# A change to a kernel

A Trainium2 kernel in raw Bass. Each change is traced through the code before it is run; then its result is given, and at the end why.

## The inputs

From the reference program:

~~~python
D_MODEL = 1024
BATCH = 1
SEQ = 256
DEPTH = 2
CHUNK = 64
HEAD_DIM = 64
ROT_DIM = HEAD_DIM // 4
ROPE_THETA = 500000.0
N_HEADS_A = 6
N_HEADS_B = 5
N_HEADS_C = 5
WIDTH_A = N_HEADS_A * HEAD_DIM
WIDTH_B = N_HEADS_B * HEAD_DIM
WIDTH_C = N_HEADS_C * HEAD_DIM
MIX_WIDTH = WIDTH_A + WIDTH_B + WIDTH_C
IDX_HEADS = 8
IDX_DIM = 64
TOPK_MAX = 256
PREV_CHUNKS = 8
BAND = (PREV_CHUNKS + 1) * CHUNK
REL_CLIP = 128
Q_BLOCK = 128
N_BRANCH = 3
FFN_HIDDEN = -(-8 * D_MODEL // (3 * 256)) * 256
RMS_EPS = 1e-6
FORGET_BIAS_LO = 2.0
FORGET_BIAS_HI = 6.0
SPLIT_SIZES = (WIDTH_A, WIDTH_A, WIDTH_A, IDX_HEADS * IDX_DIM, IDX_DIM, IDX_HEADS,
               3 * WIDTH_B, 3 * WIDTH_C, N_HEADS_C, N_BRANCH * D_MODEL)
IN_WIDTH = sum(SPLIT_SIZES)
N_MIXERS = 2
MOBA_HEADS = 16
MOBA_BLOCK = 256
MOBA_TOPK = 3
MOBA_Q_CHUNK = 32
DIL_GROUPS = ((128, 1), (512, 4), (2048, 16))
DIL_HEADS_PER_GROUP = 4
DIL_HEADS = DIL_HEADS_PER_GROUP * len(DIL_GROUPS)
DIL_BLOCK = 128
def setup_inputs(seed=0):
    out = dict(first_inputs(seed))
    for name, value in second_inputs(seed + 1).items():
        if name != "x":
            out[name + "_2"] = value
    return out
def setup_inputs(seed=0):
    import zlib
    import numpy as np
    out = dict(_drawn_inputs(seed))
    spreads = {}
    factors = {'ada_b': 3.32, 'norm1_g': 3.155}
    for name, (base, spread) in spreads.items():
        noise = np.random.default_rng([zlib.crc32(name.encode()), seed]).standard_normal(out[name].shape)
        drawn = base * np.exp(spread * noise) if base else spread * noise
        out[name] = __import__('jax').numpy.asarray(drawn.astype(out[name].dtype))
    for name, factor in factors.items():
        out[name] = (out[name] * factor).astype(out[name].dtype)
    return out
~~~

## The kernel

This version passes the check below. Parts that the changes do not touch are left out, as marked.

~~~python
from contextlib import ExitStack
import numpy as np
import concourse.bass as bass
from concourse import mybir
F32 = mybir.dt.float32
F32R = mybir.dt.float32r
I32 = mybir.dt.int32
ALU = mybir.AluOpType
ACT = mybir.ActivationFunctionType
AX_X = mybir.AxisListType.X
P = 128
S = 256
NT = S // P
D = 1024
KT = D // P
CW = 512
DEPTH = 2
DH = 64
# ... lines 19 to 27 left out
RMS_EPS, LN_EPS = 1e-6, 1e-5
# ... lines 29 to 43 left out
IN_W = GATE + 3 * D
N_PROJ = -(-PROJ_W // CW)
N_GATE = 3 * D // CW
PROJ_SRC = (0, QB, QB + 5 * DH, QB + 10 * DH, QB + 15 * DH, QB + 20 * DH, QB + 25 * DH, FC, PROJ_W)
PROJ_DST = (0, QB, KB, VB, QC, KC, VC, FC)
def proj_pieces(j):
    out = []
    for a, b, d in zip(PROJ_SRC, PROJ_SRC[1:], PROJ_DST):
# ... lines 52 to 57 left out
        else:
            out.append([lo - j * CW, d, hi - lo])
# ... lines 60 to 63 left out
FIRST_BANK = {(0, 2): 0, (0, 0): 1, (0, 3): 0, (0, 1): 1}
ADA_HOME = (("gates",) * 8 + ("mod",) * 2 + ("masks",) * 2, ("masks",) * 6 + ("gates",) * 4 + ("masks",) * 2)
NH = 5
NV = 5
UNIT_K = 2
SPLIT = 4
BRANCHES = ((0, "C"), (1, "C"), (0, "B"), (0, "A"), (1, "B"), (1, "A"))
BRANCH_K = {"A": (0, (0, 1, 2)), "B": (3, (0, 1, 2)), "C": (5, (3, 4, 5))}
BRANCH_TURNS = {21: 0, 23: 1, 24: 2, 25: 3}
def constants():
# ... lines 74 to 80 stand in the diff
    parts += [("causal", np.where(d >= 0, 0.0, NEG))]
    parts += [("band", np.where(k // CHUNK <= (P + p) // CHUNK, 0.0, NEG))]
    parts.append(("tri", np.where(P + p <= np.arange(3 * P)[None, :], 1 / SCALE, 0.0)))
    inv2 = (1.0 / (np.float32(10000.0) ** (np.arange(0, DH, 2, dtype=np.float32) / np.float32(DH)))).astype(np.float32)
    for t in range(NT):
        ang = ((t * P + p).astype(np.float32) * inv2[None]).astype(np.float32).astype(np.float64)
        parts.append((f"cc{t}", np.concatenate([np.cos(ang), np.cos(ang)], 1)))
        parts.append((f"ss{t}", np.concatenate([-np.sin(ang), np.sin(ang)], 1)))
    for g, (window, dil) in enumerate(DIL):
        parts.append((f"dil{g}", np.where((d >= 0) & (d <= window) & (d % dil == 0), 0.0, NEG)))
    at, cols = {}, 0
    for name, a in parts:
        at[name] = (cols, cols + a.shape[1])
        cols += a.shape[1]
    return np.concatenate([a for _, a in parts], 1).astype(np.float32), at
class Signal:
    def __init__(self, sem, name, book):
        self.sem, self.name, self.known, self.new = sem, name, book[0], book[1]
        self.count = 0
    def mark(self, event):
        self.count += 1
        self.new[self.name, event] = self.count
        return 1
    def at(self, event):
        return self.known[self.name, event] if self.known else 1
def plan():
    chunks, stream = [], []
    count = {"w": 0, "ada": 0, "vec": 0}
    pair = [0]
    def chunk(key, src, row0, ktiles, col0, ncols, steps=None):
        c = dict(key=key, kind="gemm", pair=pair[0] % 2, ncols=ncols, units=[])
        pair[0] += 1
        for k0 in range(0, ktiles, UNIT_K):
            n = min(UNIT_K, ktiles - k0)
            u = dict(kind="w", index=count["w"], n=n, ncols=ncols, src=(src, row0 + k0 * P, n, col0, ncols))
            u["tiles"] = [[(k0 + i, i)] for i in range(n)] if steps is None else steps[k0 // UNIT_K]
            count["w"] += 1
            c["units"].append(u)
        chunks.append(c)
# ... lines 120 to 124 left out
    def ada(l, c):
        units = []
        for i in range(KT // UNIT_K):
            units.append(dict(kind="ada", index=count["ada"], l=l, c=c, i=i))
            count["ada"] += 1
        return dict(key=("ada", l, c), kind="ada", units=units, bank=FIRST_BANK.get((l, c), c % 2))
    def norm1_g(l, half):
        return vec(("norm1_g", l, half), ("norm1_g", l), half * CW)
    def ada_vecs(l, c):
        vs = [vec(("ada_b", l, c), ("ada_b", l), c * CW)]
        if c in (2, 3):
            vs.append(norm1_g(l, c - 2))
        if c in (8, 9):
            vs.append(vec(("norm2_g", l, c - 8), ("norm2_g", l), (c - 8) * CW))
        return vs
    def put(c, vec_args=None):
        stream.extend(c["units"][:-1])
        if vec_args:
            stream.append(vec(*vec_args))
        stream.append(c["units"][-1])
    def phase(parts, adas, summed=True, lead=0, tail=0):
        units = [(l, c, n) for l, c in adas for n in range(KT // UNIT_K)]
        made = {}
        total = sum(-(-args[3] // UNIT_K) for _, args in parts) - lead - tail
        seen = sent = 0
        for vec_args, args in parts:
# ... lines 151 to 174 left out
    for l in range(DEPTH):
        parts = []
# ... lines 177 to 189 left out
        parts = []
# ... lines 191 to 203 left out
        parts = []
# ... lines 205 to 213 left out
        for cc in range(1 if l + 1 < DEPTH else 0, D // CW):
            put(chunk(("ffo", l, cc), ("w_ffn_out", l), 0, FFN // P, cc * CW, CW))
    stream.extend(vec(("final_g", h), ("final_g",), h * CW) for h in range(2))
    for i in range(2):
        heads = (MOBA_H, DIL_H)[i]
        w = 3 * heads * DH
        for j in range(-(-w // CW)):
            n = min(CW, w - j * CW)
            put(chunk(("qkv", i, j), (("moba_w_qkv", "dil_w_qkv")[i],), 0, KT, j * CW, n))
# ... lines 223 to 225 left out
        for j in range(DFF // CW):
            put(chunk(("mi", i, j), ("mlp_w_in", i), 0, KT, j * CW, CW))
# ... lines 228 to 232 left out
    for kind in ("ada", "w"):
# ... lines 234 to 236 left out
    for c in chunks:
        place = c["pair"] if c["kind"] == "gemm" else ("ada", c["bank"])
        c["before"] = last.get(place)
        last[place] = c["key"]
# ... lines 241 to 254 left out
def program(nc, ctx, dram, out, cat, book):
# ... lines 256 to 263 left out
    ada_ring = [i for i in ring if i["kind"] == "ada"]
    first_homes = ("rows",) * NPR + ("gates",) * NG + ("upper",) * NU
    def home_of(u):
        n = ada_ring.index(u)
        return first_homes[n] if n < len(first_homes) else ADA_HOME[u["l"]][u["c"]]
    for home, size in (("gates", NG), ("masks", NC), ("mod", 1), ("rows", NPR), ("upper", NU)):
# ... lines 270 to 277 left out
    def place(name, shape, dt=F32, at=None):
        size = int(np.prod(shape[1:])) * 4
        offset = plan_at[0] if at is None else at
        if at is None:
            plan_at[0] += -(-size // 32) * 32
        top.append(offset + size)
        t = nc.alloc_sbuf_tensor_at(name, list(shape), dt, offset=offset)
# ... lines 285 to 291 stand in the diff
    VEC, _ = place("row_vectors", [P, NV, CW])
    PROJ, union = place("proj_rows", [P, NT, PROJ_W])
    GATES, gates_at = place("gate_rows", [P, NT, 3 * D])
    ADA_G, _ = place("ada_units", [P, NG, UNIT_K, CW], at=gates_at)
    ADA_P, _ = place("ada_units_3", [P, NPR, UNIT_K, CW], at=union)
    assert NPR * UNIT_K * CW <= NT * PROJ_W
    AT, _ = place("turned_wide", [P, DFF // P, 2, S], F32R, at=union)
    TG, _ = place("ffn_tanh", [P, 2, NT, CW], at=union + FFN // P * 2 * S * 4)
# ... lines 300 to 305 stand in the diff
    def in_mod(name, shape):
        t, at = place(name, shape, at=free_at[0])
        free_at[0] = at + -(-int(np.prod(shape[1:])) * 4 // 32) * 32
        assert free_at[0] <= mod_at + 2 * D * 4
        return t
    QKT = in_mod("qk_turned", [P, 2, 2 * S])
    KIT = in_mod("idx_keys_turned", [P, S])
    IDX = in_mod("idx_scores", [P, 3 * P])
    KEY2 = IDX[:, 0:NT * P].rearrange("p (t n) -> p t n", t=NT)
    QKV, _ = place("qkv_rows", [P, NT, 3 * D], at=union)
    RTMP, _ = place("rotary_tmp", [P, 2, CW], at=union + DFF // P * 2 * S * 4)
    QKV_END = union + NT * 3 * D * 4
    QKT2, _ = place("qk_turned_2", [P, 3, 2 * S], at=QKV_END)
    PT2, _ = place("probs_turned_2", [P, 3, 3 * P], at=QKV_END + 3 * 2 * S * 4)
    plan_at[0] = -(-max(top) // 64) * 64
    SM, _ = place("scores", [P, 3, 3 * P])
    PT, pt_at = place("probs_turned", [P, 2, 3 * P])
    MB, mb_at = place("bias_masks", [P, HB, S])
    CM, cm_at = place("forget_masks", [P, HC, 3 * P])
    BT, _ = place("branch_turned", [P, 6, 2, S], F32R, at=mb_at)
    assert mb_at + 6 * 2 * S * 4 <= cm_at + HC * 3 * P * 4
    ADA_M, _ = place("ada_units_2", [P, NC, UNIT_K, CW], at=pt_at)
    assert pt_at + NC * UNIT_K * CW * 4 <= cm_at + HC * 3 * P * 4
    n_early, n_const = cat["inv"][1], cat["dil0"][0]
    CON, _ = place("constants", [P, n_const])
    DILM, _ = place("dilated_masks", [P, 3, S], at=cm_at)
    SMALL, _ = place("small", [P, 420])
    SQ = SM[:, :, :].rearrange("p a b -> p (a b)")[:, 0:NT * CW].rearrange("p (t n) -> p t n", t=NT)
    POS, _ = place("positions_int", [P, NT], I32)
    RB, _ = place("rel_rows", [DEPTH * HB, 2 * REL + 1], at=cm_at)
    RE, _ = place("rel_extended", [DEPTH * HB, 3 * P], at=cm_at + 2048)
    assert max(top) <= nc.sbuf_usable_end, (max(top), nc.sbuf_usable_end)
    scratch = nc.dram_tensor("rel_scratch", [DEPTH * HB, 3 * P], F32)
    def con(name):
        a, b = cat[name]
        return CON[:, a:b]
# ... lines 342 to 346 left out
    COND, CT = small(KT), small(KT)
# ... lines 348 to 352 left out
    SHIFT = ZN[:, 0:KT]
    MV, RSTD, NMR = small(4), small(2), small(2)
    BANK = [ctx.enter_context(nc.psum_tensor(f"bank{i}", [P, CW], F32)) for i in range(8)]
    SB_ = (4, 5)
    TQ, TP = 6, 7
    ONE = dict(score=1, turn=3, weigh=3, qk=QKT, pt=PT, n_pt=2, n_qk=2, sb=(SB_,), tp=(TP,), act_copies=False)
    TWO = dict(score=3, turn=5, weigh=7, qk=QKT2, pt=PT2, n_pt=3, n_qk=3, sb=(SB_, (0, 2)), tp=(TP, 3, 1), act_copies=True)
# ... lines 360 to 369 left out
    ada_in = {"gates": [sem(f"ada_in{i}") for i in range(NG)], "masks": [sem(f"ada_in_2_{i}") for i in range(NC)],
              "rows": [sem(f"ada_in_3_{i}") for i in range(NPR)], "upper": [sem(f"ada_in_4_{i}") for i in range(NU)],
              "mod": [sem("ada_in_5")]}
    vec_in = [sem(f"vec_in{i}") for i in range(NV)]
    x_in, c_in, pos_in, const_in, rel_in = (sem(n) for n in ("x_in", "c_in", "pos_in", "const_in", "rel_in"))
# ... lines 375 to 383 left out
    product = signal("product")
    drained = signal("drained")
    turned = signal("turned")
    turned_hi = signal("turned_hi")
    turned_lo = signal("turned_lo")
    rows = signal("rows")
# ... lines 390 to 406 left out
    def tile_rows(src):
        name, *ix = src
        a = dram[name]
        return a[ix[0]] if ix else (a[0] if len(a.shape) == 3 else a)
    def raw_ready(e, u):
        e.wait_ge(raw_in[u["slot"]], 16 * (u["turn"] + 1))
    def ada_raw(u):
# ... lines 414 to 419 stand in the diff
        v = vec_of[name]
        e.wait_ge(vec_in[v["index"] % NV], 16 * (v["index"] // NV + 1))
        return VEC[:, v["index"] % NV, 0:v["ncols"]]
    vectors = [i for i in stream if i["kind"] == "vec"]
    last_unit = {c["key"]: c["units"][-1]["index"] for c in chunks if c["kind"] == "gemm"}
    def freed_by(vec):
        what, *ix = vec["name"]
        if what == "norm1_g" and ix[0] == 0:
            return gained, ix[1]
        if what in ("norm1_g", "norm2_g"):
            return drained, ("ada", ix[0], ix[1] + (2 if what == "norm1_g" else 8))
        if what in ("ada_b", "b_in", "b_gate"):
            return drained, ({"ada_b": "ada", "b_in": "proj", "b_gate": "gate"}[what], *ix)
# ... lines 433 to 435 left out
    def _(sp):
        sp.dma_start(COND, dram["c"].rearrange("b (p k) -> (b p) k", p=P)).then_inc(c_in, 16)
        sp.dma_start(CON[:, 0:n_early], dram["constants"][:, 0:n_early]).then_inc(const_in, 16)
        for item in stream:
# ... lines 440 to 454 left out
            if item["kind"] == "ada":
# ... lines 456 to 464 left out
                src = dram["ada_w"][l].rearrange("(p k) n -> p k n", p=P)[:, i * UNIT_K:(i + 1) * UNIT_K, c * CW:(c + 1) * CW]
# ... lines 466 to 475 left out
        for t in range(NT):
            if t == 0:
                sp.wait_ge(rows.sem, rows.at(("h", ("end2", 1), 0, 1)))
# ... lines 479 to 483 left out
    def _(pool):
        def gain_rows(half):
            pool.wait_ge(x_in, 16)
            g = vec_ready(pool, ("norm1_g", 0, half))
            cols = slice(half * CW, (half + 1) * CW)
            for t in range(NT):
                ins = pool.tensor_tensor(O[:, t, cols], X[:, t, cols], g, ALU.mult)
# ... lines 491 to 493 left out
        def modulation_sum(u):
            pool.wait_ge(ada_in["mod"][0], 16 * (u["turn"] + 1))
            total = MOD[:, u["c"] * CW:(u["c"] + 1) * CW]
            for k in range(UNIT_K):
                kt = u["i"] * UNIT_K + k
                part = ada_raw(u)[:, k, :]
                ins = pool.tensor_scalar(part if kt else total, part, COND[:, kt:kt + 1], None, ALU.mult)
                if kt:
                    ins.then_inc(pool_chain.sem, pool_chain.mark(("scaled", u["c"], kt)))
                    pool.wait_ge(pool_chain.sem, pool_chain.at(("scaled", u["c"], kt)))
                    ins = pool.tensor_tensor(total, total, part, ALU.add)
                if k < UNIT_K - 1:
                    ins.then_inc(pool_chain.sem, pool_chain.mark(("added", u["c"], kt)))
                    pool.wait_ge(pool_chain.sem, pool_chain.at(("added", u["c"], kt)))
            ins.then_inc(ada_pooled.sem, ada_pooled.mark(u["index"]))
            pool.wait_ge(ada_pooled.sem, ada_pooled.at(u["index"]))
        pool.memset(FIRST[32:64, CW:2 * CW], 0.0).then_inc(cleared.sem, cleared.mark("shift"))
        pool.memset(FIRST[32:64, 2 * CW:4 * CW], 1.0 / 32).then_inc(cleared.sem, cleared.mark("ones"))
        pool.wait_ge(cleared.sem, cleared.at("ones"))
        gain_rows(0)
        pool.wait_ge(rows.sem, rows.at("cond"))
        for u in (i for i in ring if i["kind"] == "w"):
# ... lines 516 to 519 left out
            for b in range(n):
                pool.tensor_tensor(LO[:, s, b, 0:w], RAW[:, u["slot"], b, 0:w], HI_[:, s, b, 0:w].bitcast(F32),
                                   ALU.subtract).then_inc(lo_ready.sem, lo_ready.mark((u["index"], b)))
# ... lines 523 to 525 left out
    def _(pe):
# ... lines 527 to 535 left out
                pe.wait_ge(drained.sem, drained.at(c["before"]))
        def unit(c, i, A, tiles=range(NT), between=None):
            u = c["units"][i]
            if i == 0 and tiles[0] == 0 and c["before"] is not None:
# ... lines 540 to 556 left out
            elif i == len(c["units"]) - 1:
                ins.then_inc(product.sem, product.mark(("first tile", c["key"])))
# ... lines 559 to 569 left out
        def turn_tile(tag, src, n, ready):
# ... lines 571 to 575 left out
            for j in range(4):
                ins = pe.transpose(BANK[(TQ, TP)[n % 2]][:, j * P:(j + 1) * P],
                                   src[:, t, (4 * half + j) * P:(4 * half + j + 1) * P], con("ident"))
            ins.then_inc(turned.sem, turned.mark((tag, "tile", n)))
# ... lines 580 to 586 left out
                    turn_tile(tag, src, i, ready)
            for i in range(SPLIT):
                pe.wait_ge(turned_lo.sem, turned_lo.at((tag, "tile", 2 + i // 2)))
                unit(c, i, A, (1,))
        def ada_sum(c):
            _, l, n = c["key"]
            if c["before"] is not None and c["before"][1:] not in FIRST_BANK:
# ... lines 594 to 600 stand in the diff
                c = todo.pop(0)
                if c["kind"] == "ada":
                    ada_sum(c)
                else:
                    for i in range(len(c["units"])):
                        unit(c, i, A)
        def turn(tag, src, groups, n, ready, ntiles=KT):
# ... lines 608 to 612 left out
            for t in range(NT):
                for j in range(min(2, ntiles - 2 * g)):
                    ins = pe.transpose(BANK[(TQ, TP)[n % 2]][:, (j * NT + t) * P:(j * NT + t + 1) * P],
                                       src[:, t, (2 * g + j) * P:(2 * g + j + 1) * P], con("ident"))
            ins.then_inc(turned.sem, turned.mark((tag, g)))
        def sums():
            while todo and todo[0]["kind"] == "ada":
                ada_sum(todo.pop(0))
        def turn_and_start(tag, src, ready, A, ntiles=KT, turned_before=0, between=None):
# ... lines 622 to 631 left out
        def wide(tag, n, name, following):
# ... lines 633 to 635 left out
            for i in range(len(c["units"])):
                if i == 2 * last - 2:
                    turn_ffn(pe, turned, turned_lo, rows, drained, tag, last, width, BANK, TQ, TP, O, con)
# ... lines 639 to 642 left out
        def attention(tag, heads, src, weave, pipe):
# ... lines 644 to 656 left out
            def turn_head(h):
                if real(h):
# ... lines 659 to 662 left out
                    for at, cols in ((0, slice(S, S + P)), (P, slice(0, P)), (2 * P, slice(P, S))):
                        ins = pe.transpose(bank[:, at:at + P], SM[:, h % N_SM, cols], con("ident"))
                    ins.then_inc(p_in_psum.sem, p_in_psum.mark((tag, h)))
            for k in range(len(heads) + pipe["weigh"]):
                h = k - pipe["score"]
                if 0 <= h < len(heads) and h % 2 == 0:
# ... lines 669 to 673 left out
                    if h == 0 and heads[0]["kind"] == "I":
                        pe.wait_ge(drained.sem, drained.at(("ada", tag, (7, 9)[tag])))
# ... lines 676 to 684 left out
                if k < len(heads) and k % 2 == 0:
# ... lines 686 to 694 left out
                    for what, at in (("q", 0), ("k", S))[:2 if with_k else 1]:
                        for t in range(NT):
                            cols = KEY2[:, t, :] if one[what] == two[what] else src[:, t, one[what]:one[what] + 2 * DH]
                            ins = pe.transpose(BANK[TQ][:, at + t * P:at + (t + 1) * P], cols, con("ident"))
# ... lines 699 to 704 left out
                    weigh_head(k - pipe["weigh"])
                    weave(k)
                    turn_head(k - pipe["turn"])
        def x_rows(i):
            def ready(t, half):
                if t == 0:
                    return rows, ("h", "final" if i == 0 else ("end2", 0), 0, half)
# ... lines 712 to 731 stand in the diff
            n2_rows = lambda t, half, l=l: (rows, ("h", ("n2", l), t, half))
            if l == 0:
                tag = ("n1", l)
                c0, c1 = todo.pop(0), todo.pop(0)
                ready = lambda g: (rows, ("h", ("n1", 0), g // 2))
                turn(tag, O, range(4), 0, ready)
                turn(tag, O, range(4), 1, ready)
                pe.wait_ge(ada_used.sem, ada_used.at(shift0["units"][-1]["index"]))
                shift_sum(0, BANK[1])
                for i in (0, 1):
                    pe.wait_ge(turned_lo.sem, turned_lo.at((tag, i)))
                    unit(c0, i, HT)
                ada_sum(scale1)
                unit(c1, 0, HT)
                turn(tag, O, range(4), 2, ready)
                turn(tag, O, range(4), 3, ready)
                unit(c1, 1, HT)
                pe.wait_ge(ada_used.sem, ada_used.at(shift1["units"][-1]["index"]))
                shift_sum(1, BANK[SB_[1]])
                for c in (c0, c1):
                    for i in (2, 3):
                        pe.wait_ge(turned_lo.sem, turned_lo.at((tag, i)))
                        unit(c, i, HT)
            else:
                beginning(("n1", l), O, n1_rows, HT)
            gemms(HT, until=("proj",))
            heads = heads_one()
            pe.wait_ge(drained.sem, drained.at(("proj", l, N_PROJ - 1)))
            def weave(k, l=l):
# ... lines 761 to 764 left out
                if k < 4 * N_GATE:
                    unit(by_key["gate", l, k // 4], k % 4, HT)
# ... lines 767 to 769 left out
            def turn_heads(l, n):
# ... lines 771 to 773 left out
                for m, kt in enumerate(((6, 7), (4, 5), (3,), (0, 1), (2,))[n]):
                    for t in range(NT):
                        ins = pe.transpose(BANK[TQ][:, (m * NT + t) * P:(m * NT + t + 1) * P], O[:, t, kt * P:(kt + 1) * P], con("ident"))
                ins.then_inc(turned.sem, turned.mark((("o", l), n)))
            def branch_unit(l, cc, b, u):
                pe.wait_ge(turned_lo.sem, turned_lo.at((("o", l), {"C": (1, 0), "B": (2, 1), "A": (3, 4)}[b][u])))
                unit(by_key["branch", l, cc, b], u, HT if b == "A" else BT)
            def forget_products(l, c):
                if c == 0:
                    pe.wait_ge(rows.sem, rows.at(("logf", l)))
                    pe.wait_ge(late_const_in, 16)
                    lf = LF.rearrange("p (t h) -> p t h", t=NT)
                    pe.matmul(BANK[TP][:, 0:HC], con("tri")[:, P:2 * P], lf[:, 0, :], start=True, stop=True)
                    pe.matmul(BANK[TP][:, HC:2 * HC], con("tri")[:, S:3 * P], lf[:, 0, :], start=True, stop=False)
                    pe.matmul(BANK[TP][:, HC:2 * HC], con("tri")[:, P:S], lf[:, 1, :], start=False, stop=True)\
                        .then_inc(forget.sem, forget.mark((l, "cols")))
                    return
                pe.wait_ge(rows.sem, rows.at(("forget cols", l) if c == 1 else ("forget mask", l, c - 2)))
                pe.matmul(BANK[TP][:, 0:S], LF[:, c - 1:c].to_broadcast([P, P]), con("tri")[:, P:3 * P], start=True, stop=False)
                pe.matmul(BANK[TP][:, 0:S], LF[:, HC + c - 1:HC + c].to_broadcast([P, P]), con("tri")[:, 0:S], start=False, stop=True)\
# ... lines 794 to 813 left out
            for j in range(n_ff):
                if j < n_ff:
                    for what in ("ffg", "ffu"):
# ... lines 817 to 822 left out
                        if what == "ffg" and j:
                            turn_ffn(pe, turned, turned_lo, rows, drained, ("a", l), j - 1, min(CW, FFN - (j - 1) * CW) // P, BANK, TQ, TP, O, con)
            wide(("a", l), n_ff, "ffo", (("n1", 1), O, n1_rows) if l + 1 < DEPTH else (("x", 0), X, x_rows(0)))
        for i in range(2):
# ... lines 827 to 836 left out
            for j in range(DFF // CW):
                if j:
# ... lines 839 to 841 left out
                    turn_ffn(pe, turned, turned_lo, rows, drained, ("a2", i), j - 1, CW // P, BANK, TQ, TP, O, con)
            wide(("a2", i), DFF // CW, "mo", (("x", 1), X, x_rows(1)) if i == 0 else None)
        assert not todo
    def product_ready(e, key):
        c = by_key[key]
        if c["kind"] == "ada":
            e.wait_ge(product.sem, product.at(key))
# ... lines 849 to 856 left out
    def tile_ready(e, key, t):
        if t == 0:
            e.wait_ge(product.sem, product.at(("first tile", key)))
# ... lines 860 to 863 left out
    def _(act):
# ... lines 865 to 876 left out
        def prep_chunk(key, ahead=NH):
            prep(last_unit[key] + 1 + ahead)
        def turn_hi(tag, A, ntiles=KT, order=None, part=slice(None)):
            for m, g in list(enumerate(order or range(-(-ntiles // 2))))[part]:
                n = min(2, ntiles - 2 * g)
                act.wait_ge(turned.sem, turned.at((tag, g)))
                act.activation(A[:, 2 * g:2 * g + n, 0, :], BANK[(TQ, TP)[m % 2]][:, 0:n * S].rearrange("p (k s) -> p k s", k=n),
                               ACT.Copy).then_inc(turned_hi.sem, turned_hi.mark((tag, g)))
        def first_hi(half):
            act.wait_ge(rows.sem, rows.at(("shift", half)))
            for g in (2 * half, 2 * half + 1):
                act.wait_ge(turned.sem, turned.at((("n1", 0), g)))
# ... lines 889 to 892 left out
        def turn_hi_ffn(tag, j, n):
            for t in range(NT):
                act.wait_ge(turned.sem, turned.at((tag, j, t)))
                act.activation(AT[:, 4 * j:4 * j + n, 0, t * P:(t + 1) * P], BANK[(TQ, TP)[t]][:, 0:n * P].rearrange("p (k s) -> p k s", k=n),
                               ACT.Copy).then_inc(turned_hi.sem, turned_hi.mark((tag, j, t)))
        def turn_hi_tile(tag, A, n):
            t, half = n // 2, n % 2
            act.wait_ge(turned.sem, turned.at((tag, "tile", n)))
# ... lines 901 to 903 left out
        def squares(tag, half, event, tiles=range(NT), banks=None):
# ... lines 905 to 912 left out
        def bring_root_table(tag):
            act.activation(NMR[:, 0:1], con("eps")[:, 0:1], ACT.Sqrt).then_inc(act_chain.sem, act_chain.mark(("table", tag)))
        def root(tag, dst, src, eps, scale):
            act.wait_ge(rows.sem, rows.at(("var", tag)))
# ... lines 917 to 933 left out
        def heads_hi(l, n):
            act.wait_ge(turned.sem, turned.at((("o", l), n)))
# ... lines 936 to 989 left out
        act.wait_ge(cleared.sem, cleared.at("ones"))
        act.wait_ge(rows.sem, rows.at("cleared"))
        act.dma_start(FIRST[0:1, :], dram["ada_b"][0:1, 0:4 * CW]).then_inc(first_bias_in, 16)
        act.wait_ge(const_in, 16)
        bring_root_table(("n1", 0))
        act.wait_ge(x_in, 16)
        for half in range(2):
            squares(("n1", 0), half, (act_side, "cond"))
        root(("n1", 0), RSTD, STAT[:, 0:NT], 0, 1.0 / D)
        for what, dst in (("sin", SIN), ("cos", COS)):
            act.wait_ge(rows.sem, rows.at(what))
            act.activation(dst, dst, ACT.Sin).then_inc(act_side.sem, act_side.mark(what))
        act.wait_ge(rows.sem, rows.at("rel"))
        act.dma_start(scratch[:, :], RE[:, :]).then_inc(scratch_in, 16)
        prep(2)
        for l in range(DEPTH):
# ... lines 1006 to 1012 left out
            for j in range(N_PROJ):
                prep_chunk(("proj", l, j))
                if j == 3:
                    prep_chunk(("proj", l, j), NH + 2)
                    act.wait_ge(rows.sem, rows.at(("keys", l)))
# ... lines 1018 to 1022 left out
                if (l, j) == (1, 0):
                    act.wait_ge(ada_used.sem, ada_used.at(by_key["ada", 1, 5]["units"][-1]["index"]))
# ... lines 1025 to 1030 left out
            def weave(k, l=l):
                if k == 1:
                    act.wait_ge(rows.sem, rows.at(("nabs", l)))
                    act.activation(ZE, ZA, ACT.Exp).then_inc(act_side.sem, act_side.mark(("ze", l)))
                if k == 2:
                    act.wait_ge(rows.sem, rows.at(("zu", l)))
# ... lines 1037 to 1070 left out
        for i in range(2):
# ... lines 1072 to 1075 left out
            if i == 1:
                act.wait_ge(rows.sem, rows.at("group_max"))
                act.activation(MX[:, 0:3 * 4 * NT], NM[:, 0:3 * 4 * NT], ACT.Exp, scale=-1.0)\
                    .then_inc(act_side.sem, act_side.mark("group_exp"))
            turn_hi(("o2", i), HT, len(heads) * DH // P)
            prep_chunk(("wo", i, 0))
            across_norm(("wo", i, 1), ("mid", i), False, ("m", i))
            for j in range(DFF // CW):
                prep_chunk(("mi", i, j))
                banks = product_ready(act, ("mi", i, j))
                if j >= 2:
                    act.wait_ge(rows.sem, rows.at(("a2", i, j - 2)))
# ... lines 1088 to 1098 left out
    def _(dve):
        v = nc.vector
        step = [0]
        def link(ins):
            step[0] += 1
            ins.then_inc(chain.sem, chain.mark(step[0]))
            dve.wait_ge(chain.sem, step[0])
# ... lines 1106 to 1108 left out
        def say(ins, event):
            tell(ins, rows, event)
        pos_in_stream = {}
        for n, i in enumerate(ring):
            if i["kind"] == "w":
                pos_in_stream[i["index"]] = n
        ada_units = [(n, i) for n, i in enumerate(ring) if i["kind"] == "ada" and i["home"] != "mod"]
        ada_done = [0]
# ... lines 1117 to 1122 stand in the diff
            return not earlier or earlier[-1] in ada_drained
        def ada_upto(n):
            while ada_done[0] < len(ada_units) and ada_units[ada_done[0]][0] < n:
                _, u = ada_units[ada_done[0]]
                if u["i"] == 0:
                    if not may_begin(u["l"], u["c"]):
                        return
                ada_done[0] += 1
                cols = slice(u["c"] * CW, (u["c"] + 1) * CW)
                dve.wait_ge(ada_in[u["home"]][u["slot"]], 16 * (u["turn"] + 1))
                raw = ada_raw(u)
                partial = BANK[SB_[by_key["ada", u["l"], u["c"]]["bank"]]][:, :]
                for k in range(UNIT_K):
                    kt = u["i"] * UNIT_K + k
                    if kt == 0 and (u["l"], u["c"]) in ((0, 3), (0, 1)):
                        dve.wait_ge(cleared.sem, cleared.at("ones"))
                        dve.wait_ge(first_bias_in, 16)
                        link(v.scalar_tensor_tensor(partial, raw[:, k, :], COND[:, kt:kt + 1], FIRST[:, cols], ALU.mult, ALU.add))
                        continue
# ... lines 1142 to 1151 stand in the diff
            cols = slice(c * CW, (c + 1) * CW)
            b = vec_ready(dve, ("ada_b", l, c))
            bank = product_ready(dve, key)[0]
            ada_drained.append(key)
            name = {2: "norm1_g", 3: "norm1_g", 8: "norm2_g", 9: "norm2_g"}.get(c)
            if name is None:
                tell(v.tensor_tensor(MOD[:, cols], bank[:, :], b, ALU.add), drained, key)
# ... lines 1159 to 1161 left out
            tell(v.scalar_tensor_tensor(MOD[:, cols], bank[:, :], 1.0, g, ALU.add, ALU.mult), drained, key)
# ... lines 1163 to 1168 left out
        def after(key):
            i = order.index(key) + 1
            while i < len(order) and order[i][0] == "ada":
# ... lines 1172 to 1174 left out
        def turn_lo(tag, A, ntiles=KT, order=None, part=slice(None)):
            for m, g in list(enumerate(order or range(-(-ntiles // 2))))[part]:
                n = min(2, ntiles - 2 * g)
                dve.wait_ge(turned_hi.sem, turned_hi.at((tag, g)))
                tell(v.tensor_tensor(A[:, 2 * g:2 * g + n, 1, :], BANK[(TQ, TP)[m % 2]][:, 0:n * S].rearrange("p (k s) -> p k s", k=n),
                                A[:, 2 * g:2 * g + n, 0, :].bitcast(F32), ALU.subtract),
                    turned_lo, (tag, g))
        def turn_lo_ffn(tag, j, n):
            for t in range(NT):
                dve.wait_ge(turned_hi.sem, turned_hi.at((tag, j, t)))
                tell(v.tensor_tensor(AT[:, 4 * j:4 * j + n, 1, t * P:(t + 1) * P], BANK[(TQ, TP)[t]][:, 0:n * P].rearrange("p (k s) -> p k s", k=n),
                                AT[:, 4 * j:4 * j + n, 0, t * P:(t + 1) * P].bitcast(F32), ALU.subtract),
                    turned_lo, (tag, j, t))
        def turn_lo_tile(tag, A, n):
# ... lines 1189 to 1191 left out
            tell(v.tensor_tensor(part[:, :, 1, :], BANK[(TQ, TP)[n % 2]][:, :].rearrange("p (k s) -> p k s", k=4),
                                 part[:, :, 0, :].bitcast(F32), ALU.subtract), turned_lo, (tag, "tile", n))
        def scaled(half, coef, tiles=range(NT), to=None):
            for t in tiles:
                cols = slice(half * CW, (half + 1) * CW)
                ins = v.tensor_tensor(to[t][:, :] if to else O[:, t, cols], X[:, t, cols], MOD[:, coef + half * CW:coef + (half + 1) * CW], ALU.mult)
            link(ins)
        def root_of_squares(tag):
            for half in range(2):
                dve.wait_ge(act_side.sem, act_side.at(("squares", tag, half)))
            say(v.tensor_tensor(STAT[:, 0:NT], STAT[:, 0:NT], STAT[:, 2:2 + NT], ALU.add), ("var", tag))
            dve.wait_ge(act_side.sem, act_side.at(("root", tag)))
            link(v.reciprocal(RR[:, 0:NT], RSTD))
        def first_rows(half):
            cols = slice(half * CW, (half + 1) * CW)
            scale = ("ada", 0, 2 + half)
            dve.wait_ge(gained.sem, gained.at(half))
            bank = product_ready(dve, scale)[0]
            for t in range(NT):
                ins = v.scalar_tensor_tensor(O[:, t, cols], bank[:, :], RR[:, t:t + 1], O[:, t, cols], ALU.mult, ALU.mult)
            say(ins, ("h", ("n1", 0), half))
            ada_drained.append(scale)
        def first_shift(half):
            shift = ("ada", 0, half)
            bank = product_ready(dve, shift)[0]
            say(v.tensor_copy(SHIFT[:, 4 * half:4 * half + 4], bank[:, 4 * half:4 * half + 4]), ("shift", half))
            ada_drained.append(shift)
# ... lines 1219 to 1242 left out
        def across_rms(key, gain, factor, tag, coef, shift, next_tag):
# ... lines 1244 to 1250 left out
            def norm(t):
# ... lines 1252 to 1263 left out
                for half, bank in ((0, first), (1, second)):
                    cols = slice(half * CW, (half + 1) * CW)
                    if coef is not None:
                        say(v.scalar_tensor_tensor(O[:, t, cols], bank[:, :], RR[:, t:t + 1],
                                                   MOD[:, shift + half * CW:shift + (half + 1) * CW], ALU.mult, ALU.add),
# ... lines 1269 to 1271 left out
                    ins = v.scalar_tensor_tensor(X[:, t, cols], bank[:, :], RR[:, t:t + 1], g, ALU.mult, ALU.mult)
                    if t:
                        vec_free(("final_g", half), ins)
                    else:
                        say(ins, ("h", tag, t, half))
# ... lines 1277 to 1279 left out
        def attention(tag, heads, mask_of, weave, pipe, outputs, late=None):
# ... lines 1281 to 1291 left out
            for k in range(len(heads) + pipe["weigh"]):
                weave(k)
                h = k - pipe["score"]
                if 0 <= h < len(heads):
                    hd = heads[h]
                    if hd["kind"] == "I":
                        dve.wait_ge(act_side.sem, act_side.at(("keys", tag)))
                        dve.wait_ge(exped.sem, exped.at((tag, h)))
                        for t, cols in ((1, slice(0, S)), (0, slice(S, S + P))):
                            acc = IDX[:, cols]
                            if h == 0:
                                prev = con("band")[:, 0:S] if t else con("band")[:, P:S]
                            else:
                                prev = acc
                            ins = v.scalar_tensor_tensor(acc, SM[:, h % N_SM, cols], PROJ[:, t, WI + h:WI + h + 1], prev, ALU.mult, ALU.add)
# ... lines 1307 to 1331 left out
                tell(v.tensor_tensor(O[:, :, hd["o"]:hd["o"] + DH], bank[:, 384:512].rearrange("p (t d) -> p t d", t=NT),
                                RR[:, m:m + 2].unsqueeze(2).to_broadcast([P, NT, DH]), ALU.mult),
                    head_out, (tag, h))
            return put
        link(v.memset(FIRST[0:32, CW:4 * CW], 0.0))
        say(v.memset(FIRST[64:128, CW:4 * CW], 0.0), "cleared")
        dve.wait_ge(c_in, 16)
# ... lines 1339 to 1344 stand in the diff
            say(v.tensor_copy(RE[:, S:3 * P], RB[:, 2 * REL:2 * REL + 1].to_broadcast([DEPTH * HB, P])), "rel")
            dve.wait_ge(pos_in, 16)
            dve.wait_ge(const_in, 16)
            link(v.tensor_copy(POSF, POS[:, :]))
            for t in range(NT):
                link(v.tensor_scalar(ANG[:, 8 * t:8 * t + 8], con("inv"), POSF[:, t:t + 1], None, ALU.mult))
            magic = float(1.5 * 2 ** 23)
            two_pi = 2 * np.pi
            c1 = float(np.float32(6.28125))
            c2 = float(np.float32(round((two_pi - c1) * 2 ** 21) / 2 ** 21))
            c3 = float(np.float32(two_pi - c1 - c2))
# ... lines 1356 to 1360 left out
            pi_in = float(np.nextafter(np.float32(np.pi), np.float32(0)))
            say(v.tensor_scalar(SIN, RED, pi_in, -pi_in, ALU.min, ALU.max), "sin")
            link(v.tensor_scalar(KR, RED, float(np.pi / 2), -float(two_pi), ALU.is_gt, ALU.mult))
            link(v.scalar_tensor_tensor(RED, RED, float(np.pi / 2), KR, ALU.add, ALU.add))
            say(v.tensor_scalar(COS, RED, pi_in, -pi_in, ALU.min, ALU.max), "cos")
# ... lines 1366 to 1373 left out
        for l in range(DEPTH):
# ... lines 1375 to 1388 left out
            def rope(col, n, l, event=None):
                for t in range(NT):
# ... lines 1391 to 1399 left out
                    v.tensor_tensor(x1, a, b, ALU.subtract)
                    ins = v.tensor_tensor(x2, c, d, ALU.add)
                    if t == NT - 1 and event:
                        say(ins, event)
# ... lines 1404 to 1451 left out
            def weave(k, l=l):
# ... lines 1453 to 1458 left out
                if k == 3:
                    dve.wait_ge(forget.sem, forget.at((l, "cols")))
# ... lines 1461 to 1596 left out
        for i in range(2):
# ... lines 1598 to 1657 left out
            for j in range(DFF // CW):
                key = ("mi", i, j)
                dve.wait_ge(act_side.sem, act_side.at(("relu", i, j)))
                if j >= 2:
                    dve.wait_ge(turned.sem, turned.at((("a2", i), j - 2, 1)))
# ... lines 1663 to 1670 left out
def turn_ffn(pe, turned, turned_lo, rows, drained, tag, j, n, BANK, TQ, TP, O, con):
    signal_, event = (drained, ("ffu", tag[1], j)) if tag[0] == "a" else (rows, (*tag, j))
    pe.wait_ge(signal_.sem, signal_.at(event))
    for t in range(NT):
# ... lines 1675 to 1679 left out
        ins.then_inc(turned.sem, turned.mark((tag, j, t)))
def unit_index(key):
    chunks, _ = plan()
# ... lines 1683 to 1705 left out
~~~

## The check

Each version is built for the chip and then run in the instruction-level simulator with its race detector on. The run must end, and the outputs must be finite and agree with the reference within bounds. A version can fail by a data race, a semaphore race, a deadlock, NaN or inf, wrong values, a read of memory that it has not written, or a refusal by the build. The simulator fills memory that was never written with NaN and refuses most reads of bytes that still belong to an earlier tile.

## Change 1, to the kernel above

~~~diff
--- before.py
+++ after.py
@@ -74,7 +74,7 @@
     p = np.arange(P)[:, None]
     k = np.arange(S)[None, :]
     d = P + p - k
-    parts = [("ident", np.eye(P)), ("ones", np.ones((P, P))), ("eps", np.tile(np.array([[RMS_EPS, LN_EPS]]), (P, 1)))]
+    parts = [("ident", np.eye(P)), ("eps", np.tile(np.array([[RMS_EPS, LN_EPS]]), (P, 1)))]
     rot = DH // 4
     inv = np.float32(500000.0) ** (-np.arange(0, rot, 2, dtype=np.float32) / np.float32(rot))
     parts.append(("inv", np.tile(inv.astype(np.float32)[None], (P, 1))))
@@ -285,7 +285,10 @@
         return t, offset
     X, _ = place("x_rows", [P, NT, D])
     O, _ = place("o_rows", [P, NT, D])
-    HT, turned_at = place("turned", [P, KT + 1, 2, S], F32R)
+    HT, turned_at = place("turned", [P, KT, 2, S], F32R)
+    SUM_LO, _ = place("sum_low", [P, CW], F32R)
+    ONES_R, ones_at = place("ones_rounded", [P, P], F32R)
+    ONES, _ = place("ones", [P, P], at=ones_at)
     RAW, _ = place("raw_units", [P, NR, UNIT_K, CW])
     HI_, _ = place("hi_units", [P, NH, UNIT_K, CW], F32R)
     LO, _ = place("lo_units", [P, NH, UNIT_K, CW], F32R)
@@ -300,6 +303,7 @@
     RT, _ = place("mlp_relu", [P, 2, NT, CW], at=union + DFF // P * 2 * S * 4)
     one_end = union + max(FFN // P * 2 * S * 4 + 2 * NT * CW * 4, NT * (PROJ_W + 3 * D) * 4)
     MOD, mod_at = place("mod_rows", [P, 6 * D], at=-(-one_end // 64) * 64)
+    SUM_HI, _ = place("mod_rounded", [P, 6 * D], F32R, at=mod_at)
     ADA_U, _ = place("ada_units_4", [P, NU, UNIT_K, CW], at=mod_at + 6 * CW * 4)
     FIRST, _ = place("first_biases", [P, 4 * CW], at=turned_at + 4 * 2 * S * 4)
     free_at = [mod_at]
@@ -414,6 +418,8 @@
         if u["home"] == "mod":
             return MOD[:, 10 * CW:12 * CW].rearrange("p (k n) -> p k n", k=UNIT_K)
         return {"gates": ADA_G, "masks": ADA_M, "rows": ADA_P, "upper": ADA_U}[u["home"]][:, u["slot"], :, :]
+    def in_two(l, c):
+        return (l, c) not in FIRST_BANK and ADA_HOME[l][c] != "mod"
     def ada_done_by(u):
         return ada_pooled if u["home"] == "mod" else ada_used
     def vec_ready(e, name):
@@ -594,7 +600,12 @@
                 pair_free(c)
             by = ada_done_by(c["units"][-1])
             pe.wait_ge(by.sem, by.at(c["units"][-1]["index"]))
-            pe.matmul(BANK[SB_[c["bank"]]][:, :], con("ones"), MOD[:, n * CW:(n + 1) * CW],
+            if in_two(l, n):
+                pe.matmul(BANK[SB_[c["bank"]]][:, :], ONES_R[:, :], SUM_HI[:, n * CW:(n + 1) * CW], start=True, stop=False)
+                pe.matmul(BANK[SB_[c["bank"]]][:, :], ONES_R[:, :], SUM_LO[:, :], start=False, stop=True)\
+                    .then_inc(product.sem, product.mark(c["key"]))
+                return
+            pe.matmul(BANK[SB_[c["bank"]]][:, :], ONES[:, :], MOD[:, n * CW:(n + 1) * CW],
                       start=True, stop=True).then_inc(product.sem, product.mark(c["key"]))
         def gemms(A, n=None, until=None):
             while todo and (todo[0]["key"][0] in until or todo[0]["kind"] == "ada"):
@@ -712,20 +723,21 @@
                 return vec_used, ("final_g", half) if i == 0 else ("ln_mlp_b", 0, half)
             return ready
         pe.wait_ge(const_in, 16)
+        pe.wait_ge(rows.sem, rows.at("ones"))
         def shift_sum(half, bank):
             for j in range(4):
-                ins = pe.matmul(bank[:, 4 * half + j:4 * half + j + 1], MOD[:, half * CW + j * P:half * CW + (j + 1) * P], con("ones")[:, 0:1],
+                ins = pe.matmul(bank[:, 4 * half + j:4 * half + j + 1], MOD[:, half * CW + j * P:half * CW + (j + 1) * P], ONES[:, :][:, 0:1],
                                 start=half == 1 and j == 0, stop=j == 3)
             ins.then_inc(product.sem, product.mark(("ada", 0, half)))
         scale0, shift0, scale1, shift1 = (todo.pop(0) for _ in range(4))
         pe.wait_ge(cleared.sem, cleared.at("ones"))
         pe.wait_ge(rows.sem, rows.at("cleared"))
         pe.wait_ge(first_bias_in, 16)
-        pe.matmul(BANK[0][:, :], con("ones")[0:64, :], FIRST[0:64, 2 * CW:3 * CW], start=True, stop=False)
+        pe.matmul(BANK[0][:, :], ONES[:, :][0:64, :], FIRST[0:64, 2 * CW:3 * CW], start=True, stop=False)
         for j in range(4):
-            pe.matmul(BANK[1][:, j:j + 1], FIRST[0:1, j * P:(j + 1) * P], con("ones")[0:1, 0:1], start=j == 0, stop=False)
+            pe.matmul(BANK[1][:, j:j + 1], FIRST[0:1, j * P:(j + 1) * P], ONES[:, :][0:1, 0:1], start=j == 0, stop=False)
         pe.wait_ge(ada_used.sem, ada_used.at(scale0["units"][-1]["index"]))
-        pe.matmul(BANK[0][:, :], con("ones"), MOD[:, 2 * CW:3 * CW], start=False, stop=True)\
+        pe.matmul(BANK[0][:, :], ONES[:, :], MOD[:, 2 * CW:3 * CW], start=False, stop=True)\
             .then_inc(product.sem, product.mark(scale0["key"]))
         for l in range(DEPTH):
             n1_rows = lambda t, half: (rows, ("h", ("n1", 1), t, half))
@@ -1117,6 +1129,7 @@
         ada_pending = []
         ada_order = [c["key"] for c in chunks if c["kind"] == "ada"]
         ada_drained = []
+        in_two_done = []
         def may_begin(l, c):
             bank = by_key["ada", l, c]["bank"]
             earlier = [key for key in ada_order[:ada_order.index(("ada", l, c))] if by_key[key]["bank"] == bank]
@@ -1142,10 +1155,17 @@
                     if kt == 0:
                         link(v.tensor_scalar(partial, raw[:, k, :], COND[:, kt:kt + 1], None, ALU.mult))
                         continue
-                    total = MOD[:, cols] if kt == KT - 1 else partial
+                    total = MOD[:, cols] if kt == KT - 1 and not in_two(u["l"], u["c"]) else partial
                     ins = v.scalar_tensor_tensor(total, raw[:, k, :], COND[:, kt:kt + 1], partial, ALU.mult, ALU.add)
                     if k < UNIT_K - 1:
                         link(ins)
+                if u["i"] == KT // UNIT_K - 1 and in_two(u["l"], u["c"]):
+                    link(ins)
+                    link(v.tensor_copy(SUM_HI[:, cols], partial))
+                    if in_two_done:
+                        dve.wait_ge(product.sem, product.at(in_two_done[-1]))
+                    in_two_done.append(("ada", u["l"], u["c"]))
+                    ins = v.tensor_tensor(SUM_LO[:, :], partial, SUM_HI[:, cols].bitcast(F32), ALU.subtract)
                 tell(ins, ada_used, u["index"])
         def ada_drain(key):
             _, l, c = key
@@ -1339,6 +1359,8 @@
         dve.wait_ge(act_side.sem, act_side.at("cond"))
         link(v.scalar_tensor_tensor(COND, CT, 1.0, COND, ALU.add, ALU.mult))
         say(v.tensor_scalar(COND, COND, 0.5, None, ALU.mult), "cond")
+        dve.wait_ge(const_in, 16)
+        say(v.tensor_scalar(ONES_R[:, :], con("ident"), 0.0, 1.0, ALU.mult, ALU.add), "ones")
         def tables():
             dve.wait_ge(rel_in, 16)
             link(v.tensor_copy(RE[:, 0:S], RB[:, 1:S + 1]))
~~~

### Trace

1. Hunks in order.
- H1: drops "ones" from `constants()`; CON shrinks by 128 columns, and later offsets move through `cat`.
- H2: HT goes from `KT + 1` to `KT` slabs; adds SUM_LO [P, 512] F32R, ONES_R [P, 128] F32R, and ONES, an F32 tensor at `ones_at`.
- H3: SUM_HI, an F32R tensor [P, 6144] at `mod_at`, over MOD.
- H4: `in_two(l, c)`.
- H5: `ada_sum` issues two F32R matmuls into `BANK[SB_[bank]]` for in_two chunks, otherwise one on ONES.
- H6: PE waits on `rows` "ones"; `shift_sum` and the opening matmuls read ONES instead of `con("ones")`.
- H7: list `in_two_done`.
- H8: the last unit of an in_two chunk keeps its total in `partial`, copies it to SUM_HI, waits on `product`, writes SUM_LO.
- H9: DVE waits `const_in` and writes ONES_R, marking "ones".

2. Which chunks are in_two. FIRST_BANK holds (0,0) to (0,3). `ADA_HOME[0]` has eight "gates", then "mod" at c = 8, 9. `ADA_HOME[1]` has no "mod". So in_two covers layer 0 c = 4..7, 10, 11 and all twelve of layer 1. The plain ONES branch of `ada_sum` serves (0,3) by `ada_sum(scale1)` and (0,8), (0,9), whose sums GpSimd writes into MOD in `modulation_sum`.

3. Space. The dropped slab is 2·256·4 = 2048 B, and SUM_LO takes 512·4 = 2048 B in the same bytes, `turned_at + 16384` to `+ 18432`. ONES_R adds 512 B, CON loses 512 B. The net change is zero apart from the 64-byte rounding, and 512 is a multiple of 64. FIRST sits at `turned_at + 8192` for 4·512·4 = 8192 B, ending at `turned_at + 16384`, exactly where SUM_LO begins. No overlap.

4. Is slab 8 of HT still indexed? `turn_hi(("o2", i), HT, len(heads) * DH // P)` gives 16·64/128 = 8 and 12·64/128 = 6 tiles. `branch_unit` takes HT only for "A", whose slabs are (0, 1, 2); B and C use BT with six slabs. FFN activations use AT. The bodies of `heads_hi` and `unit` are left out. Nothing printed reaches index 8.

5. The "ones" signal. DVE: `dve.wait_ge(const_in, 16)`, then `tensor_scalar(ONES_R, ident, 0.0, 1.0, mult, add)` gives 0·ident + 1 = 1.0, exact in any rounding. "ident" still lies below `n_early = cat["inv"][1]`, so it arrives with the SP DMA on `const_in`, the second DMA issued, with no wait before it. The extra `say` shifts every later `rows` count by one, but counts come from `mark`/`at`, and only the DVE is seen incrementing `rows`. PE waits `rows.at("ones")` before its first matmul. The DVE reaches "ones" after "cond", which needs `c_in` and `act_side` "cond", neither from PE. No cycle forms here.

6. Who writes ONES under that name? `ONES, _ = place("ones", [P, P], at=ones_at)` allocates a second tensor, through `nc.alloc_sbuf_tensor_at`, on the 512 B per partition of "ones_rounded". The only write to those bytes is H9, and it names `ONES_R`. Every use of `ONES` in the diff is a read: the matmul `ONES[:, :][0:64, :]` against FIRST, the four on `ONES[:, :][0:1, 0:1]`, the scale0 matmul, `shift_sum`, and the plain branch of `ada_sum`. The name is new, so no unchanged line can write it. Elsewhere the kernel reads an F32R tensor as F32 under its own name, as in `HI_[...].bitcast(F32)`. Its other aliases are written before use: FIRST by memsets and a DMA, RE by `tensor_copy`. The check refuses most reads of bytes that still belong to an earlier tile. The bytes belong to "ones_rounded" when PE reads them as "ones". The first such read is `pe.matmul(BANK[0][:, :], ONES[:, :][0:64, :], FIRST[0:64, 2 * CW:3 * CW], ...)`, on every schedule. The values are right and ordered by step 5, yet the owner is another tensor: a fault.

7. SUM_HI against MOD names. For (0,4), cols = 2048:2560. The DVE writes `SUM_HI[:, cols]`, reads it back as `SUM_HI[:, cols].bitcast(F32)` after a `link`, PE reads SUM_HI, and `ada_drain` writes `MOD[:, cols]` after `product_ready`. Each read names the tensor last written there. The PE wait on `ada_used` covers both copies, since the SUM_LO write that carries the mark follows the linked copy. The `product` increment rides the second matmul; the Trainium skill, "TensorE: Matmul & The Clock Gate", states matmuls start and end in program order, so it covers the SUM_HI read too.

8. SUM_LO is one buffer for 18 chunks. First trip (0,4): `in_two_done` is empty and no wait is needed, SUM_LO being untouched. A middle trip, say (0,5), waits `product.at(("ada",0,4))`, the completion of the matmul reading SUM_LO. The last trip waits on its predecessor likewise. Can that wait hang? Before the change the DVE could finish a chunk in one bank while PE had not yet summed the chunk in the other bank. Now it stalls until PE issues that sum. If PE needed later DVE work first, a cycle would close. The call sites of `ada_upto` and the chunk order are left out.

9. PSUM bank `SB_[bank]`. For in_two chunks kt = 7 now writes `partial` in place, as kt = 1..6 did, and `link(ins)` precedes the copy. The copy and the subtract read the bank with one PSUM input each, within the limit in the Trainium skill, "PSUM — Partial Sum Buffer". PE overwrites the bank only after `ada_used`, which fires when the subtract completes. `start=True` on the first matmul clears the bits of the bank and overwrites all 512 columns; the second adds onto bits just set. The sum is hi + lo, so precision holds.

10. The `ada_used` mark also frees the raw slot. It now comes later than the kt = 7 read, which was linked, so the slot is released late rather than early. SUM_HI writes land in the same columns and at nearly the same point as the former `MOD[:, cols]` writes, so the overlaps with ADA_U at `mod_at + 6·CW·4`, QKT, KIT and IDX keep their order.

11. Operand legality. Both F32R matmuls have F32R on both sides, SBUF operands, 512 output columns in one bank. DVE writes to F32R outputs match `turn_lo`, whose output is HT or AT. The ONES matmuls are F32 against F32. The Trainium skill does not say more on an F32 view placed over an F32R tensor.

12. Weighing. Step 6 is met at the very first PE matmul and on every schedule, ahead of any in_two chunk. The possible hang of step 8 and the unseen HT index of step 4 rest on omitted lines and rank below it. The forecast is a refused read of bytes under the name "ones" that were written only as "ones_rounded". A pass follows only if the simulator accepts two names placed on one address.

Verdict before the run: it reads memory that it has not written, or goes out of bounds (chance of passing: 30 in 100).

### Result

The version read memory that it had not written, or went out of bounds.

~~~text
RuntimeError: Attempt to read data for sbuf tensor ones_54 (id: 11) accessed memory that's potentially conflicting with
  - ones_rounded_53 (line 284, 
~~~

## Trying a fix

Step 6 found this. In the message "ones_54" (id: 11) is the tensor behind ONES, and "ones_rounded_53", placed at line 284, is ONES_R, whose name wrote those bytes. The message is cut after "line 284, " and names no reading instruction. The repair must give every F32 read the writer's own tensor.

~~~diff
--- before.py
+++ after.py
@@ -288,6 +288,6 @@
     HT, turned_at = place("turned", [P, KT, 2, S], F32R)
     SUM_LO, _ = place("sum_low", [P, CW], F32R)
-    ONES_R, ones_at = place("ones_rounded", [P, P], F32R)
-    ONES, _ = place("ones", [P, P], at=ones_at)
+    ONES_R, _ = place("ones_rounded", [P, P], F32R)
+    ONES = ONES_R[:, :].bitcast(F32)
     RAW, _ = place("raw_units", [P, NR, UNIT_K, CW])
     HI_, _ = place("hi_units", [P, NH, UNIT_K, CW], F32R)
~~~

ONES becomes an F32 view of ONES_R, so the tensor that the DVE writes is the one the PE reads, in all plain matmuls at once. Space and counts stay as they were, and slices of a slice already appear in the kernel. SUM_HI over MOD is written and read under matching names. The risk left is a fault hidden behind the first read, above all the DVE wait on the previous in_two product, whose call sites are left out. Chance of passing: 77 in 100.

The patched version passed the check.

The run confirms that reading through the written tensor removes the refusal, and that nothing behind it fails in the simulator; the patched version was not run on a chip. The patch only quiets the check: address, values and waits stay as they were, and no overlap or part of the change is given up. The fix said that every F32 read "must" be given the writer's own tensor, which is too strong: a separate F32 tensor at bytes of its own, written with 1.0 before the PE reads it, would also satisfy the rule if there is room for it. The forecast's doubt about the DVE wait rested on left-out lines.

## Why change 1 failed

The deciding rule is the checker's, from the check's text and the message: most reads under one tensor's name of bytes last written under another's are refused, and this matmul's read is among them. Before the change the ones lay in `CON`, which a DMA filled and PE read through `con("ones")`, the same tensor. By the code only the checker objects: the bytes hold 1.0 and `pe.wait_ge(rows.sem, rows.at("ones"))` orders the read after the write (not run on a chip).

The trace in hindsight. Step 6 decided it. Steps 4 and 8 rested on left-out lines, as did step 5's claim that "cond" needs nothing from PE. The patched version keeps the eight-slab HT, the "ones" wait and the `product` wait before the `SUM_LO` write, and it passed. In the simulator, then, no index reaches slab 8 and the hang asked about in step 8 does not occur. The same pass bears out step 7: `SUM_HI` over `MOD` is accepted, each name being written before it is read. It settles nothing about the chip.

To carry over. When a change places a second tensor at an existing offset, check for each read, under either name, that the last write to those bytes before it was made under the same name. By this rule on names, a view that is only read in another dtype is accepted when it is a `bitcast` of the written tensor.
